# A change to a kernel

A Trainium2 kernel in Tile for eight cores. Each change is traced through the code before it is run; then its result is given, and at the end why.

## The inputs

From the reference program:

~~~python
D_MODEL = 1024
BATCH = 1
SEQ = 2048
DEPTH = 1
CHUNK = 64
EPS = 1e-6
HEAD_DV = 64
MIX_W = D_MODEL
RET_W = MIX_W // 4
GLA_W = MIX_W // 4
HG_W = MIX_W - RET_W - GLA_W
RET_HEADS = RET_W // HEAD_DV
HG_HEADS = HG_W // HEAD_DV
GLA_HEADS = GLA_W // HEAD_DV
RET_DK = 64
HG_DK = 64
GLA_DK = HEAD_DV // 2
RET_KW = RET_HEADS * RET_DK
HG_FD = HG_HEADS * HG_DK
GLA_KW = GLA_HEADS * GLA_DK
GLA_RANK = 16
GLA_GATE_NORM = 16.0
ROPE_BASE = 10000.0
D_FF = 256 * ((8 * D_MODEL // 3 + 255) // 256)
CONV_W = 3
IN_SIZES = (RET_KW, RET_KW, RET_W, RET_W,
            HG_FD, HG_FD, HG_W, HG_W,
            GLA_KW, GLA_KW, GLA_W, GLA_W, GLA_RANK)
N_IN = sum(IN_SIZES)
kernel_name = "hybrid_ret_hgrn2_gla_convffn_adaln"
_drawn_inputs = setup_float32
def setup_float32(seed: int = 0) -> dict:
    key = jax.random.key(0)
    ks = jax.random.split(key, 15)
    f32 = jnp.float32
    def nrm(k, shape, s):
        return jax.random.normal(k, shape, f32) * s
    return {
        "x": nrm(ks[0], (BATCH, SEQ, D_MODEL), 1.0),
        "c": nrm(ks[1], (BATCH, D_MODEL), 1.0),
        "w_in": nrm(ks[2], (DEPTH, D_MODEL, N_IN), D_MODEL ** -0.5),
        "w_gla_up": nrm(ks[3], (DEPTH, GLA_RANK, GLA_KW), GLA_RANK ** -0.5),
        "b_gla": nrm(ks[4], (DEPTH, GLA_KW), 0.01),
        "lb_logits": nrm(ks[5], (DEPTH, HG_FD), 0.5),
        "head_gain": 1.0 + nrm(ks[6], (DEPTH, MIX_W), 0.02),
        "w_out": nrm(ks[7], (DEPTH, MIX_W, D_MODEL), MIX_W ** -0.5),
        "w_ada": nrm(ks[8], (DEPTH, D_MODEL, 6 * D_MODEL), 0.5 * D_MODEL ** -0.5),
        "b_ada": nrm(ks[9], (DEPTH, 6 * D_MODEL), 0.01),
        "w_up": nrm(ks[10], (DEPTH, D_MODEL, 2 * D_FF), D_MODEL ** -0.5),
        "conv_w": nrm(ks[11], (DEPTH, CONV_W, 2 * D_FF), CONV_W ** -0.5),
        "conv_b": nrm(ks[12], (DEPTH, 2 * D_FF), 0.01),
        "w_down": nrm(ks[13], (DEPTH, D_FF, D_MODEL), D_FF ** -0.5),
        "final_gain": 1.0 + nrm(ks[14], (D_MODEL,), 0.02),
    }
def setup_float32(seed=0):
    import zlib
    import numpy as np
    out = dict(_drawn_inputs(seed))
    spreads = {}
    factors = {'b_gla': 25.135,
     'head_gain': 71.122,
     'b_ada': 4.607,
     'conv_b': 106.994,
     'final_gain': 22.307}
    for name, (base, spread) in spreads.items():
        noise = np.random.default_rng([zlib.crc32(name.encode()), seed]).standard_normal(out[name].shape)
        drawn = base * np.exp(spread * noise) if base else spread * noise
        out[name] = __import__('jax').numpy.asarray(drawn.astype(out[name].dtype))
    for name, factor in factors.items():
        out[name] = (out[name] * factor).astype(out[name].dtype)
    return out
def setup_inputs():
    return {k: jnp.asarray(v).astype(jnp.bfloat16) for k, v in setup_float32(0).items()}
~~~

## The kernel

This version passes the check below. Parts that the changes do not touch are left out, as marked.

~~~python
import numpy as np
import ml_dtypes
import concourse.bass as bass
import concourse.tile as tile
from contextlib import ExitStack
from concourse import mybir
from concourse.libnrt import PhysicalAddress, logical_to_physical_core_id
from concourse.kernels.custom_comms.operand import get_peer_info
BF = mybir.dt.bfloat16
F32 = mybir.dt.float32
U16 = mybir.dt.uint16
ACT = mybir.ActivationFunctionType
ALU = mybir.AluOpType
GROUPS = [list(range(8))]
P = 128
T = 256
KT = 8
DFF = 2816
EPS = 1e-6
LOGF_FLOOR = -28.0 * float(np.log(2.0))
LEVELS = (8, 16, 32, 64, 128)
def input_shard_spec():
    return {"x": (None, ("core_a", "core_b", "hbm"), None)}
def _bf(a):
    return np.ascontiguousarray(a).astype(ml_dtypes.bfloat16)
# ... lines 26 to 55 left out
            rot[p, :, 1, t] = -np.sin(ang) * sgn[:, None] * gq
            rot[p, :, 2, t] = np.cos(ang) * gk
            rot[p, :, 3, t] = -np.sin(ang) * sgn[:, None] * gk
    wt = np.zeros((8, P, 40), np.float32)
    for p in range(8):
        for r in range(8):
            if r < p:
                for t in range(2):
                    wt[p, :, r * 2 + t] = np.exp(lg[2 * t + i // 64] * 256.0 * (p - r))
                wt[p, :, 16 + r] = 1.0
            else:
                wt[p, :, 24 + r] = -30000.0
            if r == p - 1:
                wt[p, :, 32 + r] = 1.0
    return _bf(cbf), masks, _bf(rot.reshape(8, P, 4 * 2 * T)), wt
def kernel(tc, ins, outs):
    ET = mybir.EngineType
    with tc.manual_schedule(engines={ET.PE, ET.Activation, ET.DVE, ET.Pool, ET.SP}):
        _kernel(tc, ins, outs)
def _kernel(tc, ins, outs):
    nc = tc.nc
    out = outs[0]
    cbf_np, masks_np, rot_np, wt_np = _tables()
    cbf_d = nc.inline_tensor(cbf_np, name="cbf_tab")
    masks_d = nc.inline_tensor(masks_np, name="mask_tab")
    rot_d = nc.inline_tensor(rot_np, name="rot_tab")
    wt_d = nc.inline_tensor(wt_np, name="w_tab")
    w_in = ins["w_in"]
    w_up = ins["w_up"]
    w_down = ins["w_down"]
    w_out = ins["w_out"]
    w_ada = ins["w_ada"]
    SYNC = mybir.DependencyInfo(mybir.DependencyClass.Sync, mybir.DependencyReason.DATA)
    with ExitStack() as es:
        cp = es.enter_context(tc.sbuf_pool(name="cp", bufs=1))
        wp = es.enter_context(tc.sbuf_pool(name="wp", bufs=8))
        pes = ExitStack()
        ps = [pes.enter_context(tc.psum_pool(name="ps", bufs=4))]
        mes = ExitStack()
        mp = mes.enter_context(tc.sbuf_pool(name="mp", bufs=1))
        dp = mes.enter_context(tc.sbuf_pool(name="dp", bufs=2))
        cur = [mp]
        def st(shape, dt, name, tag=None):
            return cur[0].tile(shape, dt, name=name, tag=tag or name)
        def ct(shape, dt, name):
            return cp.tile(shape, dt, name=name)
        def mm(name="mmb"):
            return ps[0].tile([P, 512], F32, name=name, tag="mm")
        def acc(name="accb"):
            return ps[0].tile([P, 512], F32, name=name, tag="acc")
        def pair(name="pair"):
            return ps[0].tile([P, 2, 512], F32, name=name, tag="pair", bufs=2)
        V = nc.vector
        A = nc.scalar
        G = nc.gpsimd
        PE = nc.tensor
        S = nc.sync
        def matmul(o, l, r, start=True, stop=True, **kw):
            return PE.matmul(o, lhsT=l, rhs=r, start=start, stop=stop, **kw)
        def wchunk(name):
            return wp.tile([P, KT, 512], BF, name=name, tag="w")
        def flat(ap):
            return ap.rearrange("p a t -> p (a t)")
        def open_collective(dst):
            ces = ExitStack()
            cc = ces.enter_context(tc.collective(replica_groups=GROUPS, shared_outs=[dst], sems=1))
            return ces, cc
        def send_all(ces, cc, dst, src, pat="R p f -> S p R f"):
            (recv,) = cc.sems
            inc = cc.remote_dma_broadcast_einops(dst, src, remote_sem=recv, repeat=pat)
            cc.wait_inc(recv, inc, acquire=[dst])
            ces.close()
            return cc.last_trigger
        xt = ct([P, 2, 1024], BF, "xt")
        cb = ct([P, 640], BF, "cb")
        sm = st([80, P], BF, "sm")
        wadA = st([P, KT, 256], BF, "wadA", "wadA")
        xsrc = ins["x"][0, :, :].rearrange("(t p) d -> t p d", p=P)
        S.dma_start(out=xt[:, 0, :], in_=xsrc[0])
        A.dma_start(out=sm[0:8, :], in_=ins["c"][0, :].rearrange("(r p) -> r p", p=P))
        A.dma_start(out=cb[:, 0:128], in_=cbf_d[:, 0:128])
        A.dma_start(out=xt[:, 1, :], in_=xsrc[1])
        pid = nc.partition_id(engines=[mybir.EngineType.SP, mybir.EngineType.Activation])
        ldA = S.dma_start(out=wadA[:], in_=w_ada[0, :, bass.ds(pid * 256, 256)].rearrange("(k p) c -> p k c", p=P))
        mallA = st([P, 8, 2], F32, "mallA")
        ccA = open_collective(mallA[:])
        G.dma_start(out=sm[8:56, :], in_=ins["b_ada"][0, :].rearrange("(r p) -> r p", p=P))
        G.dma_start(out=sm[56:64, :], in_=ins["head_gain"][0, :].rearrange("(r p) -> r p", p=P))
        G.dma_start(out=sm[64:65, :], in_=ins["b_gla"][0:1, :])
        gup = st([16, P], BF, "gup")
        G.dma_start(out=gup[:], in_=ins["w_gla_up"][0, :, :])
        def load_cols(dst, src, c0, n, eng=S):
            return eng.dma_start(out=dst, in_=src[0, :, c0:c0 + n].rearrange("(k p) c -> p k c", p=P))
        walow = st([P, KT, 16], BF, "walow")
        wc = []
        def load_chunk(parts):
            w = wchunk(f"wc{len(wc)}")
            ds = [load_cols(w[:, :, d0:d0 + n], w_in, c0, n) for (d0, c0, n) in parts]
            wc.append(w)
            return ds[0]
        ident = cb[:, 0:128]
        blk64 = cb[:, 128:256]
        onesm = cb[:, 256:384]
        causal = cb[:, 384:512]
        perm = cb[:, 512:640]
        load_chunk([(0, 1536, 256)])
        eps = ct([P, 1], F32, "eps")
        V.memset(eps[:], EPS)
        onec = st([P, T], BF, "onec")
        V.memset(onec[:], 1.0)
        mhalf = ct([P, 1], F32, "mhalf")
        V.memset(mhalf[:], -0.5)
        onef = ct([P, 1], F32, "onef")
        V.memset(onef[:], 1.0)
        A.preload_act_table_set("natural_log_exp_and_others")
        cps = pair("cps")
        cpsb = cps[:, 0, :].bitcast(BF)
        PE.transpose(cpsb[:, 0:8], sm[0:8, :], ident[0:8, 0:8])
        ctx_ = st([P, 8], F32, "ct")
        cex = st([P, 8], F32, "cex")
        cact = st([P, 8], BF, "cact")
        V.tensor_copy(out=ctx_[:], in_=cpsb[:, 0:8])
        A.activation(out=cex[:], in_=cpsb[:, 0:8], func=ACT.Exp, scale=-1.0)
        V.tensor_scalar(out=cex[:], in0=cex[:], scalar1=1.0, scalar2=None, op0=ALU.add)
        V.reciprocal(out=cex[:], in_=cex[:])
        V.tensor_tensor(out=cact[:], in0=ctx_[:], in1=cex[:], op=ALU.mult)
        def mod_slice(wad, n, name):
            pt = mm()
            for c in range(n):
                for k in range(KT):
                    matmul(pt[:, c:c + 1], wad[:, k, c * P:(c + 1) * P], cact[:, k:k + 1], k == 0, k == KT - 1)
            sl = st([P, n], F32, name)
            V.tensor_copy(out=sl[:], in_=pt[:, 0:n])
            return sl
        def warm(n):
            b = mm("warm")
            for _ in range(n):
                matmul(b[:, 0:P], ident, ident)
        sq_j = st([P, 1024], BF, "sq_j", "sj")
        ssx = st([P, 4], F32, "ssx")
        rsx = st([P, 2], F32, "rsx")
        xn = st([P, 2, 1024], BF, "xn", "td")
        def rstd(dst, a, b):
            V.tensor_scalar(out=dst, in0=b, scalar1=1.0 / 1024, scalar2=EPS, op0=ALU.mult, op1=ALU.add)
            A.activation(out=dst, in_=a, func=ACT.Ln, scale=1.0 / 1024, bias=dst)
            A.activation(out=dst, in_=dst, func=ACT.Exp, scale=-0.5)
        def rms_sq(t):
            A.activation(out=sq_j[:, 0:512], in_=xt[:, t, 0:512], func=ACT.Square, accum_out=ssx[:, 2 * t:2 * t + 1])
            V.scalar_tensor_tensor(out=sq_j[:, 512:1024], in0=xt[:, t, 512:1024], scalar=1.0, in1=xt[:, t, 512:1024], op0=ALU.mult, op1=ALU.mult, accum_out=ssx[:, 2 * t + 1:2 * t + 2])
        rms_sq(0)
        rstd(rsx[:, 0:1], ssx[:, 0:1], ssx[:, 1:2])
        rms_sq(1)
        V.tensor_scalar(out=xn[:, 0, :], in0=xt[:, 0, :], scalar1=rsx[:, 0:1], scalar2=None, op0=ALU.mult)
        rstd(rsx[:, 1:2], ssx[:, 2:3], ssx[:, 3:4])
        warm(20)
        mslA = mod_slice(wadA, 2, "mslA")
        warm(8)
        trigA = send_all(*ccA, mallA[:], mslA[:])
        V.tensor_scalar(out=xn[:, 1, :], in0=xt[:, 1, :], scalar1=rsx[:, 1:2], scalar2=None, op0=ALU.mult)
        rot = st([P, 4, 2, T], BF, "rot", "tc")
        wt = ct([P, 40], F32, "wt")
        masks = st([P, 320], U16, "masks")
        first = load_cols(wc[0][:, :, 256:512], w_in, 1792, 256)
        tc.add_manual_dep(first.ins, trigA.ins.name, SYNC, reason="the exchange goes first")
        load_chunk([(0, 3072, 256)])
        load_cols(walow[:], w_in, 3840, 16)
        load_chunk([(0, 1024, 512)])
        S.dma_start(out=cb[:, 128:640], in_=cbf_d[:, 128:640])
        load_chunk([(0, 2048, 512)])
        S.dma_start(out=rot[:].rearrange("p a t c -> p (a t c)"), in_=rot_d[bass.ds(pid, 1), :, :].rearrange("a p c -> p (a c)"))
        load_chunk([(0, 0, 512)])
        load_chunk([(0, 512, 256), (256, 3328, 256)])
        S.dma_start(out=masks[:], in_=masks_d[:, :])
        S.dma_start(out=wt[:], in_=wt_d[bass.ds(pid, 1), :, :].rearrange("a p c -> p (a c)"))
        wadB = wchunk("wadB")
        S.dma_start(out=wadB[:], in_=w_ada[0, :, bass.ds(pid * 512 + 2048, 512)].rearrange("(k p) c -> p k c", p=P))
        load_chunk([(0, 768, 256), (256, 3584, 256)])
        load_chunk([(0, 2560, 512)])
        pidS = S.partition_id()
        A.preload_act_table_set("softplus")
        def warm_q(n):
            b = pair("warmq")
            for _ in range(n):
                matmul(b[:, 0, 0:P], ident, ident)
        smp = pair("smp")
        smpb = smp[:, 0, :].bitcast(BF)
        PE.transpose(smpb[:, 0:65], sm[0:65, :], ident[0:65, 0:65])
        par = ct([P, 65], F32, "par")
        V.tensor_copy(out=par[:], in_=smpb[:, 0:65])
        bada = ct([P, 48], F32, "bada")
        V.tensor_copy(out=bada[:], in_=par[:, 8:56])
        V.tensor_scalar(out=bada[:, 8:16], in0=par[:, 16:24], scalar1=1.0, scalar2=None, op0=ALU.add)
        V.tensor_scalar(out=bada[:, 32:40], in0=par[:, 40:48], scalar1=1.0, scalar2=None, op0=ALU.add)
        hgain = par[:, 56:64]
        nbg = st([P, 1], F32, "nbg")
        V.tensor_scalar(out=nbg[:], in0=par[:, 64:65], scalar1=-1.0, scalar2=None, op0=ALU.mult)
        xpb = [mm()[:].bitcast(BF).rearrange("p (k t) -> p k t", k=2 * 2, t=T) for _ in range(4)]
        for t in range(2):
            for k in range(KT):
                PE.transpose(xpb[k // 2][:, k % 2, t * P:(t + 1) * P], xn[:, t, k * P:(k + 1) * P], ident)
        warm_q(8)
        modA = st([P, 16], F32, "modA")
        V.tensor_tensor(out=modA[:], in0=mallA[:].rearrange("p r c -> p (r c)"), in1=bada[:, 0:16], op=ALU.add)
        hT = st([P, KT, T], BF, "hT", "hT")
        for k in (0, 2, 1, 3, 4, 6, 5, 7):
            if k % 4 < 2:
                V.tensor_scalar(out=hT[:, k, :], in0=xpb[k // 2][:, k % 2, :], scalar1=modA[:, 8 + k:9 + k], scalar2=modA[:, k:k + 1], op0=ALU.mult, op1=ALU.add)
            else:
                A.activation(out=hT[:, k, :], in_=xpb[k // 2][:, k % 2, :], func=ACT.Identity, scale=modA[:, 8 + k:9 + k], bias=modA[:, k:k + 1])
        def projT(bank, half, w, c0, m=P):
            for k in range(KT):
                matmul(bank[0:m, half * T:half * T + T], w[:, k, c0:c0 + m], hT[:, k, :], k == 0, k == KT - 1)
        def proj2(w, c0):
            b = mm()
            projT(b, 0, w, c0)
            projT(b, 1, w, c0 + P)
            return b
        WHF, WA, WHQ, WHI, WR, WV, WG, WHG = wc
        sp = st([P, 5, T], F32, "sp", "ta")
        sz = st([P, 4, T], F32, "sz", "tb")
        kt = st([P, 5, T], BF, "kt")
        qt = st([P, 5, T], BF, "qt")
        kd = st([P, 7, T], BF, "kd")
        qi = st([P, 7, T], BF, "qi")
        lf = sp
        cum = st([P, 5, T], F32, "cum")
        kflat = flat(kt[:])
        qflat = flat(qt[:])
        sd = [st([P, 4, 2, P], BF, f"sd{g}") for g in range(4)]
        sx = [st([P, 4, P], BF, f"sx{g}") for g in range(4)]
        sblk = st([P, 8, P], BF, "sblk", "sj")
        for g in range(1, 4):
            G.memset(sd[g][:], 0.0)
        uall = st([P, 8, 468], BF, "uall")
        for i in range(2):
            b = mm()
            for k in range(KT):
                for half in range(2):
                    c0 = i * 256 + half * P
                    matmul(b[:, half * T:half * T + T], WHF[:, k, c0:c0 + P], hT[:, k, :], k == 0 and half == 0, k == KT - 1, skip_group_check=True)
            cs = slice(2 * i, 2 * i + 2)
            A.activation(out=flat(sp[:, cs, :]), in_=b[:], func=ACT.Softplus, scale=-1.0)
            A.activation(out=flat(sz[:, cs, :]), in_=b[:], func=ACT.Softplus)
            V.tensor_scalar(out=lf[:, cs, :], in0=sp[:, cs, :], scalar1=-1.0, scalar2=LOGF_FLOOR, op0=ALU.mult, op1=ALU.max)
            for t in range(2 * i, 2 * i + 2):
                V.tensor_tensor_scan(out=cum[:, t, :], data0=onec[:], data1=lf[:, t, :], initial=0.0, op0=ALU.mult, op1=ALU.add)
        b_al = mm()
        projT(b_al, 0, walow, 0, 16)
        al = st([16, T], BF, "al")
        V.tensor_copy(out=al[:], in_=b_al[0:16, 0:T])
        b = proj2(WA, 0)
        V.tensor_copy(out=qt[:, 4, :], in_=b[:, 0:T])
        V.tensor_scalar(out=kt[:, 4, :], in0=b[:, T:2 * T], scalar1=float(32.0 ** -0.5), scalar2=None, op0=ALU.mult)
        b = mm()
        matmul(b[:, 0:T], gup[:], al[:])
        A.activation(out=sp[:, 4, :], in_=b[:, 0:T], func=ACT.Softplus, scale=-1.0, bias=nbg[:])
        A.preload_act_table_set("natural_log_exp_and_others")
        V.tensor_scalar(out=lf[:, 4, :], in0=sp[:, 4, :], scalar1=-1.0 / 16, scalar2=LOGF_FLOOR, op0=ALU.mult, op1=ALU.max)
        V.tensor_tensor_scan(out=cum[:, 4, :], data0=onec[:], data1=lf[:, 4, :], initial=0.0, op0=ALU.mult, op1=ALU.add)
        x2s = cp.tile([P, 5 * T], F32, name="dbase", tag="x2")
        def diff(w, ref, eng, nm, d=None):
            d = dp.tile([P, 5 * T], F32, name="dd" + nm, tag="dd", bufs=3) if d is None else d
            cv = cum[:].rearrange("p a (b w) -> p (a b) w", w=w)
            eng.tensor_tensor(out=d[:].rearrange("p (b w) -> p b w", w=w), in0=cv, in1=cv[:, :, ref:ref + 1].to_broadcast([P, 5 * T // w, w]), op=ALU.subtract)
            return d
        def etile():
            return dp.tile([P, 5 * T], BF, name="ee", tag="ee", bufs=2)
        A.activation(out=flat(kt[:, 0:4, :]), in_=flat(sz[:]), func=ACT.Exp, scale=-1.0)
# ... lines 324 to 329 left out
        V.tensor_copy(out=ub[:, 448:453], in_=cum[:, :, T - 1])
        V.tensor_tensor(out=ub[:, 453:458], in0=cum[:, :, T - 1], in1=ub[:, 448:453], op=ALU.subtract)
        V.memset(ub[:, 466:468], 0.0)
        def gated_q(i):
            b = proj2(WHQ, i * 256)
            sg = dp.tile([P, 512], F32, name="qsg", tag=f"t{i + 1}", bufs=1)
            A.activation(out=sg[:], in_=b[:], func=ACT.Exp, scale=-1.0)
            A.activation(out=sg[:], in_=sg[:], func=ACT.Ln, bias=onef[:])
            A.activation(out=sg[:], in_=sg[:], func=ACT.Exp, scale=-1.0)
            return b, sg
        def gated_q2(i, b, sg):
            V.tensor_tensor(out=flat(qt[:, 2 * i:2 * i + 2, :]), in0=b[:], in1=sg[:], op=ALU.mult)
        xl = {}
        def level(h, eng=V):
            d = d_lv[h]
            e = etile()
            x_ = st([P, 5, T], BF, f"xl{h}", {8: "ta", 64: "tb"}.get(h))
            dv = d[:].rearrange("p (b o w) -> p b o w", o=2, w=h)
            ev = e[:].rearrange("p (b o w) -> p b o w", o=2, w=h)
            xv = x_[:].rearrange("p a (b o w) -> p (a b) o w", o=2, w=h)
            for o, sc, src in ((0, -1.0, kflat), (1, 1.0, qflat)):
                A.activation(out=ev[:, :, o, :], in_=dv[:, :, o, :], func=ACT.Exp, scale=sc)
                sv = src.rearrange("p (b o w) -> p b o w", o=2, w=h)
                eng.tensor_tensor(out=xv[:, :, o, :], in0=sv[:, :, o, :], in1=ev[:, :, o, :], op=ALU.mult)
            xl[h] = x_
        def halves(hd):
            return slice(64 * hd, 64 * hd + 64)
        mb = masks[:, 0:128]
        mlv = {8: masks[:, 128:192], 16: masks[:, 192:256], 32: masks[:, 256:320]}
        def merge_level(dst, src, h, nh):
            dv = dst.rearrange("p a t (b o w) -> p (a t) b o w", o=2, w=h)[:, :, :, 1, :]
            sv = src.rearrange("p a (b w) -> p a b w", w=h)
            if h <= 16:
                m = mlv[h].rearrange("p (b w) -> p b w", w=h).unsqueeze(1).to_broadcast([P, nh * 2, 64 // h, h])
                V.copy_predicated(out=dv, mask=m, data=sv)
            else:
                for b in range(64 // h):
                    pp = slice(2 * h * b, 2 * h * b + h)
                    A.copy(out=dv[pp, :, b, :], in_=sv[pp, :, b, :])
        def oddcols(x_, pp, a, t, h):
            return x_[pp, a, t * P:(t + 1) * P].rearrange("p (b o w) -> p b o w", o=2, w=h)[:, :, 1, :]
        def ret_scores(hd):
            pp = halves(hd)
            b = mm()
            bv = b[:].rearrange("p (a t c) -> p a t c", a=2, t=2)
            for a in range(2):
                for t in range(2):
                    matmul(bv[:, a, t, :], kd[pp, a, t * P:(t + 1) * P], qi[pp, a, t * P:(t + 1) * P])
            V.tensor_tensor(out=sd[0][:, 2 * hd:2 * hd + 2, :, :].rearrange("p a t c -> p (a t) c"),
                            in0=b[:].rearrange("p (a c) -> p a c", c=P), in1=causal.unsqueeze(1).to_broadcast([P, 4, P]), op=ALU.mult)
            b = mm()
            for a in range(2):
                matmul(b[:, a * P:(a + 1) * P], kd[pp, a, 0:P], qi[pp, a, P:T])
            A.copy(out=flat(sx[0][:, 2 * hd:2 * hd + 2, :]), in_=b[:, 0:256])
        def hg_base(hd):
            q = pair("hgb")
            pp = halves(hd)
            for ta in range(4):
                for t in range(2):
                    i = 2 * ta + t
                    matmul(q[:, i // 4, (i % 4) * P:(i % 4 + 1) * P], kb[pp, ta, t * P:(t + 1) * P], qb[pp, ta, t * P:(t + 1) * P])
            V.copy_predicated(out=sd[1 + hd][:].rearrange("p a t c -> p (a t) c"), mask=mb.unsqueeze(1).to_broadcast([P, 8, P]),
                              data=q[:].rearrange("p n (a c) -> p (n a) c", c=P))
        def hg_level(h):
            for hd in range(2):
                pp = halves(hd)
                b = mm()
                for a in range(4):
                    for t in range(2):
                        matmul(b[:, (2 * a + t) * 64:(2 * a + t + 1) * 64], xl[h][pp, a, t * P:(t + 1) * P], oddcols(xl[h], pp, a, t, h))
                merge_level(sd[1 + hd][:], b[:].rearrange("p (a c) -> p a c", c=64), h, 4)
        def hg_x():
            for hd in range(2):
                pp = halves(hd)
                b = mm()
                for a in range(4):
                    matmul(b[:, a * P:(a + 1) * P], xl[128][pp, a, 0:P], xl[128][pp, a, P:T])
                A.copy(out=flat(sx[1 + hd][:]), in_=b[:])
        def gla_base(j):
            q = pair("glb")
            for i in range(2):
                hd = 2 * j + i
                pp = slice(32 * hd, 32 * hd + 32)
                for t in range(2):
                    matmul(q[:, i, t * 256:t * 256 + P], kb[pp, 4, t * P:(t + 1) * P], qb[pp, 4, t * P:(t + 1) * P], tile_position=(32 * hd, 0))
                matmul(q[:, i, 128:256], xl[128][pp, 4, 0:P], xl[128][pp, 4, P:T], tile_position=(32 * hd, 0))
            qv = q[:].rearrange("p a (t c) -> p (a t) c", t=2)
            V.copy_predicated(out=sd[3][:, 2 * j:2 * j + 2, :, :].rearrange("p a t c -> p (a t) c"), mask=mb.unsqueeze(1).to_broadcast([P, 4, P]), data=qv[:, :, 0:P])
            A.copy(out=sx[3][:, 2 * j:2 * j + 2, :], in_=q[:, :, 128:256])
        def gla_levels(j):
            q = pair("gll")
            for i in range(2):
                hd = 2 * j + i
                pp = slice(32 * hd, 32 * hd + 32)
                for li, h in enumerate((8, 16, 32, 64)):
                    for t in range(2):
                        matmul(q[:, i, t * 256 + li * 64:t * 256 + li * 64 + 64], xl[h][pp, 4, t * P:(t + 1) * P], oddcols(xl[h], pp, 4, t, h), tile_position=(32 * hd, 0))
            qv = q[:].rearrange("p a (t c) -> p (a t) c", t=2)
            for li, h in enumerate((8, 16, 32, 64)):
                merge_level(sd[3][:, 2 * j:2 * j + 2, :, :], qv[:, :, li * 64:li * 64 + 64], h, 2)
        gt = st([P, 8, T], BF, "gt")
        def gate(w, c0, o):
            b = proj2(w, c0)
            A.copy(out=flat(gt[:, o:o + 2, :]), in_=b[:])
        vt = st([P, 2, 1024], BF, "vt")
        def values(t, w):
            b = mm()
            for k in range(KT):
                matmul(b[:], hT[:, k, t * P:(t + 1) * P], w[:, k, :], k == 0, k == KT - 1)
            return b
        def rot_raw(b):
            raw = dp.tile([P, 512], BF, name="raw", tag="raw")
            A.copy(out=raw[:], in_=b[:])
            return raw
        def rot_mul(raw, ia, tag):
            r = dp.tile([P, 2, 2, T], BF, name="rcs", tag=tag, bufs=1)
            for i in range(2):
                V.tensor_tensor(out=flat(r[:, i, :, :]), in0=raw[:], in1=flat(rot[:, ia + i, :, :]), op=ALU.mult)
            return r
        def rot_sum(r, dst):
            b = mm()
            matmul(b[:], ident, flat(r[:, 0, :, :]), True, False)
            matmul(b[:], perm, flat(r[:, 1, :, :]), False, True)
            V.tensor_copy(out=flat(dst), in_=b[:])
# ... lines 454 to 456 left out
        A.activation(out=e[:], in_=d_end[:], func=ACT.Exp, scale=-1.0)
        V.tensor_tensor(out=flat(kd[:, 2:7, :]), in0=kflat, in1=e[:], op=ALU.mult)
# ... lines 459 to 461 left out
        V.tensor_copy(out=vt[:, 0, 256:768], in_=b0[:])
        e = etile()
        A.activation(out=e[:], in_=d_base[:], func=ACT.Exp, scale=-1.0)
        gated_q2(1, *gq1)
        kb = st([P, 5, T], BF, "kb")
        V.tensor_tensor(out=flat(kb[:]), in0=kflat, in1=e[:], op=ALU.mult)
        b1 = values(1, WHI)
        e = etile()
        A.activation(out=e[:], in_=d_base[:], func=ACT.Exp)
        V.tensor_copy(out=vt[:, 1, 256:768], in_=b1[:])
        qb = st([P, 5, T], BF, "qb", "te")
        V.tensor_tensor(out=flat(qb[:]), in0=qflat, in1=e[:], op=ALU.mult)
# ... lines 474 to 476 left out
        kdt = st([P, 2, 7, P], BF, "kdt", "wadA")
        btp = pair("btp")
        btv = [btp[:, t, :].bitcast(BF).rearrange("p (a c) -> p a c", c=P) for t in range(2)]
        for t in range(2):
# ... lines 481 to 487 left out
        d_lv[16] = diff(32, 15, G, "16")
        A.copy(out=vt[:, 0, 0:256], in_=v0[:, 0:256])
        A.copy(out=vt[:, 0, 768:1024], in_=v0[:, 256:512])
        hg_base(0)
        level(64)
        e = etile()
        A.activation(out=e[:], in_=flat(cum[:]), func=ACT.Exp)
        G.tensor_tensor(out=flat(qi[:, 2:7, :]), in0=qflat, in1=e[:], op=ALU.mult)
        v1 = values(1, WV)
        bt2 = mm()
        bt2v = bt2[:].rearrange("p (t a c) -> p t a c", t=2, a=2)
        for t in range(2):
# ... lines 500 to 502 left out
        V.tensor_copy(out=kdt[:, :, 0:2, :], in_=bt2v)
        V.tensor_copy(out=vt[:, 1, 0:256], in_=v1[:, 0:256])
        V.tensor_copy(out=vt[:, 1, 768:1024], in_=v1[:, 256:512])
        ubv = ub[:, 0:448].rearrange("p (a c) -> p a c", c=64)
        uh = mm()
        for a in range(2, 6):
            for t in range(2):
                matmul(uh[:, (a - 2) * P:(a - 1) * P], kdt[:, t, a, :], vt[:, t, a * P:(a + 1) * P], t == 0, t == 1)
        uhv = uh[:].rearrange("p (a c) -> p a c", c=P)
        for hd in range(2):
            pp = halves(hd)
            A.copy(out=ubv[pp, 2:6, :], in_=uhv[pp, :, 64 * hd:64 * hd + 64])
        mslB = mod_slice(wadB, 4, "mslB")
        V.tensor_copy(out=ub[:, 458:462], in_=mslB[:])
        V.tensor_tensor(out=ub[:, 462:466], in0=mslB[:], in1=ub[:, 458:462], op=ALU.subtract)
        ur = mm()
        for a in (6, 0, 1):
            o = ur[:, 256:512] if a == 6 else ur[:, a * P:(a + 1) * P]
            for t in range(2):
                matmul(o, kdt[:, t, a, :], vt[:, t, a * P:a * P + (256 if a == 6 else P)], t == 0, t == 1)
        for hd in range(4):
            pp = slice(32 * hd, 32 * hd + 32)
            A.copy(out=ubv[pp, 6, :], in_=ur[pp, 256 + 64 * hd:256 + 64 * hd + 64])
        urv = ur[:, 0:256].rearrange("p (a c) -> p a c", c=P)
        for hd in range(2):
            pp = halves(hd)
            V.tensor_copy(out=ubv[pp, 0:2, :], in_=urv[pp, :, 64 * hd:64 * hd + 64])
        trigU = send_all(*ccU, uall[:], ub[:])
        d_lv[32] = diff(64, 31, G, "32")
        hg_base(1)
        hg_level(8)
        bq = proj2(WR, 0)
        level(16)
        rawq = rot_raw(bq)
        wo = []
        for hf in range(2):
            w = wchunk(f"wo{hf}")
            ld = load_cols(w[:], w_out, hf * 512, 512)
            if hf == 0:
                tc.add_manual_dep(ld.ins, trigU.ins.name, SYNC, reason="the exchange goes first")
            wo.append(w)
        cvr = ct([88, 2, P], BF, "cvr")
        cwv = ins["conv_w"][0, :, :].rearrange("t (f p) -> t f p", p=P)
        S.dma_start(out=cvr[0:44, 0, :], in_=cwv[0])
        S.dma_start(out=cvr[44:88, 0, :], in_=cwv[1])
        S.dma_start(out=cvr[0:44, 1, :], in_=cwv[2])
        S.dma_start(out=cvr[44:88, 1, :], in_=ins["conv_b"][0, :].rearrange("(f p) -> f p", p=P))
        fg = ct([P, 1024], BF, "fg")
        S.dma_start(out=fg[:], in_=ins["final_gain"][:].partition_broadcast(P))
        fgq, ways = {}, {}
        for n in (64, 32):
            c = 8 * n
            fgq[n] = ct([P, c], BF, f"fgq{n}")
            for h in range(P // n):
                S.dma_start(out=fgq[n][n * h:n * h + n, :], in_=ins["final_gain"][h * c:h * c + c].partition_broadcast(n))
            ways[n] = ct([P, P], F32, f"ways{n}")
        def gate_silu(w, c0, o):
            b = proj2(w, c0)
            A.activation(out=flat(gt[:, o:o + 2, :]), in_=b[:], func=ACT.Silu)
        level(128)
        rq = rot_mul(rawq, 0, "t2")
        level(32)
        gate(WG, 256, 6)
        G.memset(sblk[:], 0.0)
        rot_sum(rk, kd[:, 0:2, :])
        lg_all = st([P, 8, 5], F32, "lg_all")
        G.tensor_tensor(out=lg_all[:], in0=uall[:, :, 448:453], in1=uall[:, :, 453:458], op=ALU.add)
        lm = st([P, 8, 5], F32, "lm")
        G.tensor_tensor(out=lm[:], in0=lg_all[:], in1=wt[:, 16:24].unsqueeze(2).to_broadcast([P, 8, 5]), op=ALU.mult)
        suf = st([P, 8, 5], F32, "suf")
        G.memset(suf[:, 6:8, :], 0.0)
        for r in range(5, -1, -1):
            G.tensor_tensor(out=suf[:, r, :], in0=suf[:, r + 1, :], in1=lm[:, r + 1, :], op=ALU.add)
        G.tensor_tensor(out=suf[:], in0=suf[:], in1=wt[:, 24:32].unsqueeze(2).to_broadcast([P, 8, 5]), op=ALU.add)
        wr = st([P, 8, 7], F32, "wr")
        G.tensor_copy(out=wr[:, :, 0:2], in_=wt[:, 0:16].rearrange("p (r t) -> p r t", t=2))
        modB = ct([P, 32], F32, "modB")
        G.tensor_tensor(out=modB[:].rearrange("p (r c) -> p r c", c=4), in0=uall[:, :, 458:462], in1=uall[:, :, 462:466], op=ALU.add)
        G.tensor_tensor(out=modB[:], in0=modB[:], in1=bada[:, 16:48], op=ALU.add)
        pu = st([P, 7, 7, 64], BF, "pu", "tc")
        def weigh(eng, r0, r1):
            eng.tensor_tensor(out=pu[:, r0:r1], in0=uall[:, r0:r1, 0:448].rearrange("p r (a c) -> p r a c", c=64),
                              in1=wr[:, r0:r1, :].unsqueeze(3).to_broadcast([P, r1 - r0, 7, 64]), op=ALU.mult)
        def rows_diag(c0, name):
            dg = st([P, KT, P], BF, name + "d", {"g1": "wadA"}.get(name))
            G.tensor_tensor(out=dg[:], in0=ident.unsqueeze(1).to_broadcast([P, KT, P]), in1=modB[:, c0:c0 + KT].unsqueeze(2).to_broadcast([P, KT, P]), op=ALU.mult)
            return dg
        def rows(dg, g):
            for hf in range(2):
                b = mm()
                matmul(b[:], onesm, dg[:, 4 * hf:4 * hf + 4, :].rearrange("p a c -> p (a c)"))
                if g is g1r:
                    A.copy(out=g[:, hf * 512:hf * 512 + 512], in_=b[:])
                else:
                    V.tensor_copy(out=g[:, hf * 512:hf * 512 + 512], in_=b[:])
        g1r = st([P, 1024], BF, "g1r", "td")
        g2r = ct([P, 1024], BF, "g2r")
        def scale_wo(eng, hf, k0, k1):
            eng.tensor_tensor(out=wo[hf][:, k0:k1, :], in0=wo[hf][:, k0:k1, :], in1=g1r[:, hf * 512:hf * 512 + 512].unsqueeze(1).to_broadcast([P, k1 - k0, 512]), op=ALU.mult)
        dg1 = rows_diag(0, "g1")
        hg_level(64)
        A.activation(out=wr[:, :, 2:7], in_=suf[:], func=ACT.Exp)
        A.preload_act_table_set("silu_and_others")
        gate_silu(WG, 0, 0)
        weigh(V, 3, 7)
        weigh(G, 0, 3)
        dg2 = rows_diag(24, "g2")
        rot_sum(rq, qi[:, 0:2, :])
        hg_level(16)
        rows(dg1, g1r)
        for k in (4, 6):
            for hf in range(2):
                scale_wo(G, hf, k, k + 2)
        for n, m in ((64, ident), (32, ways[64])):
            for h in range(P // n):
                G.tensor_tensor(out=ways[n][:, n * h:n * h + n], in0=m[:, 0:n], in1=m[:, n:2 * n], op=ALU.add)
        for n in (64, 32):
            G.tensor_scalar(out=ways[n][:], in0=ways[n][:], scalar1=1.0 / 1024, scalar2=None, op0=ALU.mult)
        hg_x()
        ret_scores(0)
        ret_scores(1)
        A.activation(out=flat(gt[:, 6:8, :]), in_=flat(gt[:, 6:8, :]), func=ACT.Silu)
        gla_base(0)
        gla_base(1)
        rows(dg2, g2r)
        gate_silu(WHG, 0, 2)
        gate_silu(WHG, 256, 4)
        A.preload_act_table_set("natural_log_exp_and_others")
        cvp = mm()
        cvb = cvp[:].bitcast(BF)
        cv = ct([P, 176], F32, "cv")
        for i in range(2):
            PE.transpose(cvb[:, i * 88:i * 88 + 88], cvr[:, i, :], ident[0:88, 0:88])
        V.tensor_copy(out=cv[:], in_=cvb[:, 0:176])
        sps = mm()
        for i, r in enumerate((3, 4, 5, 6, 0, 1, 2)):
            matmul(sps[:, 0:448], ident, flat(pu[:, r, :, :]), i == 0, i == 6)
        spv = sps[:, 0:448].rearrange("p (a c) -> p a c", c=64)
        for hd in range(2):
            pp = halves(hd)
            V.tensor_copy(out=sblk[pp, 0:6, 64 * hd:64 * hd + 64], in_=spv[pp, 0:6, :])
        for hd in range(4):
            pp = slice(32 * hd, 32 * hd + 32)
            A.copy(out=sblk[pp, 6 + hd // 2, 64 * (hd % 2):64 * (hd % 2) + 64], in_=spv[pp, 6, :])
        hg_level(32)
        gla_levels(0)
        gla_levels(1)
        for hf in range(2):
            scale_wo(V, hf, 0, 4)
        hall = ct([P, 8, 16], BF, "hall")
        ccH = open_collective(hall[:])
        pes.close()
        ps[0] = es.enter_context(tc.psum_pool(name="ps2", bufs=4, reuse_waits="tile"))
        def s_of(ot, hd):
            if ot < 2:
                g, ix = 0, 2 * hd + ot
            elif ot < 6:
                g, ix = 1 + hd, ot - 2
            else:
                g, ix = 3, 2 * (ot - 6) + hd
            return sd[g][:, ix, 0, :], sd[g][:, ix, 1, :], sx[g][:, ix, :]
        oT = st([P, 8, T], BF, "oT", "tb")
        kw = dict(skip_group_check=True)
        o_, sq_, rs_ = {}, {}, {}
        def av(i):
            o_[i] = o = mm("oq")
            for sub in range(2):
                ot = 2 * i + sub
                for hd in range(2):
                    pp = halves(hd)
                    s0, s1, sxx = s_of(ot, hd)
                    vc = ot * P + hd * 64
                    c0 = sub * T
                    matmul(o[pp, c0:c0 + P], vt[:, 0, vc:vc + 64], s0, sub == 0, False, **kw)
                    matmul(o[pp, c0 + P:c0 + T], vt[:, 1, vc:vc + 64], s1, False, False, **kw)
                    matmul(o[pp, c0 + P:c0 + T], vt[:, 0, vc:vc + 64], sxx, False, False, **kw)
        def inter(i):
            o = o_[i]
            for sub in range(2):
                ot = 2 * i + sub
                matmul(o[:, sub * T:sub * T + T], sblk[:, ot, :], qi[:, min(ot, 6), :], False, True, **kw)
            sq_[i] = dp.tile([P, 512], BF, name="osq", tag="raw")
            A.activation(out=sq_[i][:], in_=o[:], func=ACT.Square)
        def onorm1(i):
            b = acc()
            matmul(b[:], blk64, sq_[i][:])
            rs_[i] = dp.tile([P, 512], F32, name="ors", tag="dd", bufs=3)
            A.activation(out=rs_[i][:], in_=b[:], func=ACT.Ln, bias=eps[:])
            A.activation(out=rs_[i][:], in_=rs_[i][:], func=ACT.Exp, scale=-0.5)
        def onorm2(i):
            on = dp.tile([P, 512], BF, name="on", tag="ee", bufs=2)
            V.tensor_tensor(out=on[:], in0=o_[i][:], in1=rs_[i][:], op=ALU.mult)
            for ot in (2 * i, 2 * i + 1):
                V.scalar_tensor_tensor(out=oT[:, ot, :], in0=on[:, (ot % 2) * T:(ot % 2) * T + T], scalar=hgain[:, ot:ot + 1], in1=gt[:, ot, :], op0=ALU.mult, op1=ALU.mult)
        yo = {}
        def outproj(t, k0, k1):
            for hf in range(2):
                if (t, hf) not in yo:
                    yo[t, hf] = acc() if t else mm("yo0")
                if k0 == k1 or (k0 == 0 and not t):
                    matmul(yo[t, hf][:], ident, xt[:, t, hf * 512:hf * 512 + 512], True, False)
                for k in range(k0, k1):
                    matmul(yo[t, hf][:], oT[:, k, t * P:(t + 1) * P], wo[hf][:, k, :], False, k == KT - 1)
        av(0)
        inter(0)
        av(1)
        inter(1)
        onorm1(0)
        outproj(1, 0, 0)
        av(2)
        inter(2)
        onorm1(1)
        av(3)
        onorm2(0)
        inter(3)
        onorm1(2)
        onorm2(1)
        onorm1(3)
        outproj(1, 0, 2)
        outproj(0, 0, 2)
        onorm2(2)
        outproj(1, 2, 4)
        outproj(0, 2, 4)
        onorm2(3)
        outproj(1, 4, 6)
        outproj(1, 6, 8)
        x2 = cp.tile([P, 2, 1024], BF, name="x2", tag="x2")
        ss2 = ct([P, 4], F32, "ss2")
        rs2 = ct([P, 2], F32, "rs2")
        sq_j = st([P, 1024], BF, "sq_jb", "sj")
        xn2 = st([P, 2, 1024], BF, "xn2", "ta")
        h2 = ct([P, KT, T + 2], BF, "h2")
        hal = ct([P, KT, 2], BF, "hal")
        def norm2_sq(t, hf):
            A.activation(out=sq_j[:, hf * 512:hf * 512 + 512], in_=yo[t, hf][:], func=ACT.Square, accum_out=ss2[:, 2 * t + hf:2 * t + hf + 1])
        def keep(t, hf):
            V.tensor_copy(out=x2[:, t, hf * 512:hf * 512 + 512], in_=yo[t, hf][:])
        def norm2(t):
            rstd(rs2[:, t:t + 1], ss2[:, 2 * t + 1:2 * t + 2], ss2[:, 2 * t:2 * t + 1])
            A.activation(out=xn2[:, t, 640:1024], in_=x2[:, t, 640:1024], func=ACT.Identity, scale=rs2[:, t:t + 1])
            V.tensor_scalar(out=xn2[:, t, 0:640], in0=x2[:, t, 0:640], scalar1=rs2[:, t:t + 1], scalar2=None, op0=ALU.mult)
        def second_t(t, nd):
            bb = [acc()[:].bitcast(BF).rearrange("p (k c) -> p k c", c=P) for _ in range(2)]
            for k in range(KT):
                g = 0 if k < nd else 1
                PE.transpose(bb[g][:, k, :], xn2[:, t, k * P:(k + 1) * P], ident)
            return bb
        def second_e(t, nd, bb):
            for k in range(KT):
                dst = h2[:, k, 2 + t * P:2 + (t + 1) * P]
                if k < nd:
                    V.tensor_scalar(out=dst, in0=bb[0][:, k, :], scalar1=modB[:, 16 + k:17 + k], scalar2=modB[:, 8 + k:9 + k], op0=ALU.mult, op1=ALU.add)
                else:
                    A.activation(out=dst, in_=bb[1][:, k, :], func=ACT.Identity, scale=modB[:, 16 + k:17 + k], bias=modB[:, 8 + k:9 + k])
        norm2_sq(1, 0)
        keep(1, 1)
        norm2_sq(1, 1)
        keep(1, 0)
        norm2(1)
        outproj(0, 4, 8)
        bb1 = second_t(1, 5)
        norm2_sq(0, 0)
        keep(0, 1)
        second_e(1, 5, bb1)
        V.tensor_copy(out=hal[:], in_=h2[:, :, T:T + 2])
        trigH = send_all(*ccH, hall[:], flat(hal[:]))
        norm2_sq(0, 1)
        keep(0, 0)
        norm2(0)
        mes.close()
        fp = es.enter_context(tc.sbuf_pool(name="fp", bufs=1, reuse_waits="tile"))
        cur[0] = fp
        dp = es.enter_context(tc.sbuf_pool(name="dp2", bufs=2, reuse_waits="tile"))
        at = st([P, 22, T], BF, "at")
        sq_j = st([P, 1024], BF, "sq_j2")
        wdp = st([P, 22, 1024], BF, "wdn")
        wu = []
        def load_up(c):
            w = wchunk(f"wu{c}")
            ld = load_cols(w[:, :, 0:256], w_up, c * 256, 256)
            if c == 0:
                tc.add_manual_dep(ld.ins, trigU.ins.name, SYNC, reason="the exchange goes first")
            load_cols(w[:, :, 256:512], w_up, DFF + c * 256, 256)
            wu.append(w)
        for c in range(6):
            load_up(c)
        for c in range(11):
            ld = S.dma_start(out=wdp[:, 2 * c:2 * c + 2, :], in_=w_down[0, c * 256:(c + 1) * 256, :].rearrange("(k p) c -> p k c", p=P))
            if c == 0:
                tc.add_manual_dep(ld.ins, trigH.ins.name, SYNC, reason="the exchange goes first")
            if c in (3, 5):
                load_up(6 + c // 5)
        for c in range(8, 11):
            load_up(c)
        every = st([P, 8, 1024], BF, "every")
        QS = ((0, 64), (64, 32), (96, 32))
        everyq = [st([P, 8, 8 * n], BF, f"everyq{q}") for q, (_, n) in enumerate(QS)]
        TA, TB = 1, 0
        yb = {}
        def y(t, hf):
            return yb[t, hf][:]
        def down(t, hf, f0, f1):
            if f0 == 0:
                yb[t, hf] = acc("yb")
                matmul(y(t, hf), ident, x2[:, t, hf * 512:hf * 512 + 512], True, False)
            for f in range(f0, f1):
                matmul(y(t, hf), at[:, f, t * P:(t + 1) * P], wdp[:, f, hf * 512:hf * 512 + 512], False, f == 21)
        def down_q(q, f0, f1):
            t0, n = QS[q]
            if f0 == 0:
                yb[q] = acc("yq")
            tk = slice(TB * P + t0, TB * P + t0 + n)
            for f in range(f0 - (f0 == 0), f1):
                for h in range(P // n):
                    cs = slice(h * 8 * n, h * 8 * n + 8 * n)
                    l, r = (ident[:, t0:t0 + n], x2[:, TB, cs]) if f < 0 else (at[:, f, tk], wdp[:, f, cs])
                    matmul(yb[q][n * h:n * h + n, 0:8 * n], l, r, f < 0, f == 21, skip_group_check=True, tile_position=(0, n * h))
        def up(b, w, gate, f, lo, hi):
            c0 = gate * 256 + (f % 2) * P
            for k in range(KT):
                matmul(b[:, lo:hi], w[:, k, c0:c0 + P], h2[:, k, lo:hi], k == 0, k == KT - 1)
        def tap2(b, f):
            a_ = dp.tile([P, T], F32, name="cva", tag="cva", bufs=4)
            A.activation(out=a_[:], in_=b[:, 2:T + 2], func=ACT.Identity, scale=cv[:, 88 + f:89 + f], bias=cv[:, 132 + f:133 + f])
            return a_
        def taps01(b, f, a_):
            V.scalar_tensor_tensor(out=a_[:], in0=b[:, 1:T + 1], scalar=cv[:, 44 + f:45 + f], in1=a_[:], op0=ALU.mult, op1=ALU.add)
            o_ = dp.tile([P, T], BF, name="cvo", tag="cvo", bufs=4)
            V.scalar_tensor_tensor(out=o_[:], in0=b[:, 0:T], scalar=cv[:, f:f + 1], in1=a_[:], op0=ALU.mult, op1=ALU.add)
            return o_
        def glu(f, val, gat):
            sg = dp.tile([P, T], BF, name="sg", tag="sg", bufs=2)
            A.activation(out=sg[:], in_=gat[:], func=ACT.Silu)
            V.tensor_tensor(out=at[:, f, :], in0=sg[:], in1=val[:], op=ALU.mult)
# ... lines 837 to 839 left out
        for f in range(2):
            for gate in range(2):
                early[f, gate] = mm()
                up(early[f, gate], wu[f // 2], gate, f, P + 2, T + 2)
            if f == 1:
# ... lines 845 to 857 left out
        for f in range(20):
            w = wu[f // 2]
            bs = []
            for gate in range(2):
                if f < 2:
                    b = early[f, gate]
                else:
                    b = acc() if f == 2 else mm()
                    up(b, w, gate, f, 0, T + 2)
                bs.append(b)
# ... lines 868 to 882 left out
        def up_part(f, t):
            b = mm()
            for gate in range(2):
                c0 = gate * 256 + (f % 2) * P
                for k in range(KT):
                    matmul(b[:, gate * 256:gate * 256 + P + 2], wu[f // 2][:, k, c0:c0 + P], h2[:, k, t * P:t * P + P + 2], k == 0, k == KT - 1)
            return b
        def conv_part(f, b):
            r = []
            for gate in range(2):
                g, c0 = gate * 22 + f, gate * 256
                a_ = dp.tile([P, T], F32, name="cva", tag="cva", bufs=4)[:, 0:P]
                A.activation(out=a_, in_=b[:, c0 + 2:c0 + P + 2], func=ACT.Identity, scale=cv[:, 88 + g:89 + g], bias=cv[:, 132 + g:133 + g])
                r.append(a_)
            for gate in range(2):
                g, c0 = gate * 22 + f, gate * 256
                o_ = dp.tile([P, T], BF, name="cvo", tag="cvo", bufs=4)[:, 0:P]
# ... lines 900 to 903 left out
        def glu_part(f, t, val, gat):
            sg = dp.tile([P, T], BF, name="sg", tag="sg", bufs=2)[:, 0:P]
            A.activation(out=sg, in_=gat, func=ACT.Silu)
            V.tensor_tensor(out=at[:, f, t * P:t * P + P], in0=sg, in1=val, op=ALU.mult)
        def late(t, first=None):
            parts = [up_part(f, t) for f in (20, 21)]
            c20 = conv_part(20, parts[0])
            if first is not None:
                glu(*first)
            c21 = conv_part(21, parts[1])
            glu_part(20, t, *c20)
            glu_part(21, t, *c21)
        late(TA, prev)
        for hf in range(2):
            down(TA, hf, 18, 19)
        down_q(0, 0, 4)
        for hf in range(2):
            down(TA, hf, 19, 20)
        down_q(0, 4, 8)
        for hf in range(2):
# ... lines 924 to 930 left out
        def finish_tile():
            for hf in range(2):
                cs = slice(hf * 512, hf * 512 + 512)
                A.activation(out=sq_j[:, cs], in_=y(TA, hf), func=ACT.Square, accum_out=ss3[:, hf:hf + 1])
                if hf == 0:
                    V.tensor_tensor(out=pre[:], in0=y(TA, hf), in1=fg[:, cs], op=ALU.mult)
            rs = rs3[:, 0:1]
            V.tensor_scalar(out=rs, in0=ss3[:, 0:1], scalar1=1.0 / 1024, scalar2=EPS, op0=ALU.mult, op1=ALU.add)
            V.scalar_tensor_tensor(out=rs, in0=ss3[:, 1:2], scalar=1.0 / 1024, in1=rs, op0=ALU.mult, op1=ALU.add)
            G.tensor_tensor(out=rs, in0=rs, in1=mhalf[:], op=ALU.pow)
            A.activation(out=fin[:, 0:512], in_=pre[:], func=ACT.Identity, scale=rs)
            V.scalar_tensor_tensor(out=fin[:, 512:1024], in0=y(TA, 1), scalar=rs, in1=fg[:, 512:1024], op0=ALU.mult, op1=ALU.mult)
        def finish_sq(q):
            c = 8 * QS[q][1]
            A.activation(out=sq_j[:, 0:c], in_=yb[q][:, 0:c], func=ACT.Square, accum_out=ss3[:, 2 + q:3 + q])
            preq = dp.tile([P, 512], BF, name="preq", tag="preq", bufs=3)[:, 0:c]
            V.tensor_tensor(out=preq, in0=yb[q][:, 0:c], in1=fgq[c // 8][:], op=ALU.mult)
            return preq
        def finish_q(q, preq):
            n = QS[q][1]
            b = mm()
            rs = rs3[:, 1 + q:2 + q]
            matmul(b[:, 0:1], ways[n][:], ss3[:, 2 + q:3 + q])
            A.activation(out=rs, in_=b[:, 0:1], func=ACT.Ln, bias=eps[:])
            A.activation(out=rs, in_=rs, func=ACT.Exp, scale=-0.5)
            c = 3 * n
            A.activation(out=finq[q][:, 0:c], in_=preq[:, 0:c], func=ACT.Identity, scale=rs)
            V.tensor_scalar(out=finq[q][:, c:8 * n], in0=preq[:, c:8 * n], scalar1=rs, scalar2=None, op0=ALU.mult)
# ... lines 959 to 975 left out
        def rows_of(q):
            t0, n = QS[q]
            return out[0, :, :].rearrange("(r t) (h d) -> h t r d", t=T, d=8 * n)[:, TB * P + t0:TB * P + t0 + n]
        def store_own(q):
            o = rows_of(q)
            S.dma_start(out=o[:, :, 0, :], in_=finq[q][:])
        def store_part(eng, q, h):
            n = QS[q][1]
            eng.dma_start(out=rows_of(q)[h][:, 1:8, :], in_=everyq[q][n * h:n * h + n, 1:8, :])
# ... lines 985 to 1025 left out
def _core(arm, logical):
    node = arm.node_id_4
    return PhysicalAddress.from_phys(logical_to_physical_core_id(logical, node), node_id=node)
~~~

## The check

Each version is built for the chip and then run in the instruction-level simulator with its race detector on. The run must end, and the outputs must be finite and agree with the reference within bounds. A version can fail by a data race, a semaphore race, a deadlock, NaN or inf, wrong values, a read of memory that it has not written, or a refusal by the build. The simulator fills memory that was never written with NaN and refuses most reads of bytes that still belong to an earlier tile. Tile gives a tile its slot at its first write; tiles of one tag take their slots in the order in which the code first writes them, while other ready work may be reordered; a deadlock over slots is found when the kernel is built. The race detector takes semaphore waits and drains, with what follows from them, as order. Queue order serves between TensorE's matmuls and transposes, except in the row-tile case below; on another engine it does not order a compute instruction's write after an earlier compute instruction's read, whatever the distance. It also counts as data races, when nothing orders them, two engines on one PSUM bank and 32-partition quadrant, reads included; two matmuls from different row tiles of one tiling mode into one bank and quadrant; and two Pool instructions in which different Q7 cores both read or both write the same 16 partitions, the cores being counted from each operand's start partition. A wait on an engine's compute instruction covers its earlier compute instructions. Most reads of SBUF or PSUM bytes last written under another tensor's name are refused, padding included.

## Change 1, to the kernel above

~~~diff
--- before.py
+++ after.py
@@ -168,8 +168,8 @@
         onef = ct([P, 1], F32, "onef")
         V.memset(onef[:], 1.0)
         A.preload_act_table_set("natural_log_exp_and_others")
-        cps = pair("cps")
-        cpsb = cps[:, 0, :].bitcast(BF)
+        cps = mm("cps")
+        cpsb = cps[:].bitcast(BF)
         PE.transpose(cpsb[:, 0:8], sm[0:8, :], ident[0:8, 0:8])
         ctx_ = st([P, 8], F32, "ct")
         cex = st([P, 8], F32, "cex")
@@ -624,7 +624,12 @@
         A.activation(out=flat(gt[:, 6:8, :]), in_=flat(gt[:, 6:8, :]), func=ACT.Silu)
         gla_base(0)
         gla_base(1)
+        hg_level(32)
         rows(dg2, g2r)
+        gla_levels(0)
+        gla_levels(1)
+        for hf in range(2):
+            scale_wo(V, hf, 0, 4)
         gate_silu(WHG, 0, 2)
         gate_silu(WHG, 256, 4)
         A.preload_act_table_set("natural_log_exp_and_others")
@@ -643,12 +648,7 @@
             V.tensor_copy(out=sblk[pp, 0:6, 64 * hd:64 * hd + 64], in_=spv[pp, 0:6, :])
         for hd in range(4):
             pp = slice(32 * hd, 32 * hd + 32)
-            A.copy(out=sblk[pp, 6 + hd // 2, 64 * (hd % 2):64 * (hd % 2) + 64], in_=spv[pp, 6, :])
-        hg_level(32)
-        gla_levels(0)
-        gla_levels(1)
-        for hf in range(2):
-            scale_wo(V, hf, 0, 4)
+            V.tensor_copy(out=sblk[pp, 6 + hd // 2, 64 * (hd % 2):64 * (hd % 2) + 64], in_=spv[pp, 6, :])
         hall = ct([P, 8, 16], BF, "hall")
         ccH = open_collective(hall[:])
         pes.close()
~~~

### Trace

1. Hunks in order.
 - `cps = mm("cps")`, `cpsb = cps[:].bitcast(BF)`: the first PSUM tile leaves tag "pair" (2 slots of 2 banks) for tag "mm" (4 slots of 1 bank).
 - After `gla_base(1)`: `hg_level(32)` goes in front of `rows(dg2, g2r)`; `gla_levels(0)`, `gla_levels(1)` and both `scale_wo(V, hf, 0, 4)` go after it, ahead of the WHG gates.
 - The four sblk copies of `spv[pp, 6, :]` go from A to V; the old block is removed.

2. Shape of cps. `mm` gives [128, 512] F32, which bitcasts to [128, 1024] bf16. `cpsb[:, 0:8]` is written by the transpose of `sm[0:8, :]`, eight 2-byte elements, so four whole words. Both readers take exactly `cpsb[:, 0:8]`; nothing unwritten is read. V and A read one bank, but as one tensor, which Tile orders.

3. Do the mm slots still turn over early on? First writes go cps slot 0, warm(20) 1, mslA's `pt` 2, warm(8) 3, then xpb0..xpb3 in 0..3. xpb0 waits for `V.tensor_copy(out=ctx_[:]...)` and the Exp, both ahead of it. xpb2 waits for the copy of `pt` to `sl`, which does not need xpb. warm tiles have no reader; their successors are PE writes, and both sides use all 128 rows, so TensorE queue order serves. The transpose of `sm[0:8, :]` uses few rows, but its readers lie between it and xpb0. No cycle.

4. Later rotation. From the fifth mm tile on, each waits for an earlier mm tile to be released; cps alters that only at the start. Tag pair loses its first tile, so smp starts it. Space stays 4 + 2·2 = 8 banks, since `acc` is not used before `ps2`.

5. Is everything hg_level(32) reads ready? `xl[32]` comes from `level(32)`, issued before `gate(WG, 256, 6)`. `hg_base(0)`, `hg_base(1)`, levels 8, 64 and 16 precede it in both versions, so the write order into sd[1] and sd[2] is the same. With h=32 the copies cover rows 0..31 with columns 32..63 for b=0, and rows 64..95 with columns 96..127 for b=1. The order among writers of these bytes has not moved.

6. gla_levels. It reads xl[8], xl[16], xl[32], xl[64] and sd[3] after both gla_base calls. Pair order remains glb0, glb1, gll0, gll1, with only mm tiles between. gll0 waits for the V and A reads of glb0, which stand ahead on their queues. Within one tile, i=0 and i=1 write different banks, so the row tiles 32·hd never share a bank. Does an early xl read end too soon for a reused slot? The next users of "ta" and "tb" are xn2 and oT, written only after av.

7. scale_wo on V for k 0..4. `rows(dg1, g1r)` fills g1r on A, and G already scales k 4..8, so wo has been requested; the load waits on trigU, issued long before. V blocking there holds up nothing that trigU needs. The k ranges 0..4 and 4..8 are disjoint.

8. Mm order in the moved stretch: ret_scores tiles, hg32 two, dg2 rows two, gates two, cvp, sps. Each waits on a reader earlier in the code: cvp waits for the first hg32 tile's A copies, sps for the second's; the gates wait for those before. dg2 is built on G earlier. No reader depends on a later matmul.

9. Activation tables. Moved A.copy calls now run with silu_and_others loaded; the Trainium skill's ScalarE page says copy is filler in every set. Both Silu gates still precede the natural-log preload.

10. sblk on V. Input is one PSUM operand [32, 64], output bf16 SBUF, legal for VectorE. For hd=3: partitions 96..127, tile 7, columns 64..127. The 64-partition copies write tiles 0..5 only, so no overlap; `G.memset(sblk[:], 0.0)` precedes. The sps bank now has PE and V only.

11. Pool change. If tag order decides placement, ps2's first "mm" tiles may now cover other old banks; the printed code does not fix this. `reuse_waits="tile"` makes them wait for earlier tiles' users, all issued before. `av` starts with `sub == 0`, which clears the bank in quadrants 0-1 for hd=0 and 2-3 for hd=1, so leftover bits do not matter.

12. Weighing. No fault is found; left-out lines 324-329 and others hold nothing that decides here. The riskiest new access is gla_levels and hg_level(32) reading xl earlier, closed by `level(32)` before `gate(WG, 256, 6)`; next is bank reuse by ps2, closed by its tile waits. The forecast is a pass.

Verdict before the run: it passes the check (chance of passing: 88 in 100).

### Result

The version passed the check.

## Why change 1 passed

A near version deadlocked:

~~~text
concourse.bass_interp.DeadlockException: Deadlock detected!
Core 0, ins I-1059, BassTilePoolBoundary (release boundary of pool ps) from kernel.py::651 deadlocked waiting for instruction I-1100, InstTensorCopy from kernel.py::709 to complete in instruction I-1059
Core 0, ins I-1059, BassTilePoolBoundary (release boundary of pool ps) from kernel.py::651 deadlocked waiting for instruction I-1099, InstTensorCopy from kernel.py::709 to complete in instruction I-1059
Core 0, ins I-1059, BassTilePoolBoundary (release boundary of pool ps) from kernel.py::651 deadlocked waiting for instruction I-5032, BassTileRelease from test.py::544 to start in instruction I-1059
[cut]
~~~

From that version to this one:

~~~diff
--- before.py
+++ after.py
@@ -647,4 +647,7 @@
             pp = halves(hd)
             V.tensor_copy(out=sblk[pp, 0:6, 64 * hd:64 * hd + 64], in_=spv[pp, 0:6, :])
+        for hd in range(4):
+            pp = slice(32 * hd, 32 * hd + 32)
+            V.tensor_copy(out=sblk[pp, 6 + hd // 2, 64 * (hd % 2):64 * (hd % 2) + 64], in_=spv[pp, 6, :])
         hall = ct([P, 8, 16], BF, "hall")
         ccH = open_collective(hall[:])
@@ -705,7 +708,4 @@
         av(1)
         inter(1)
-        for hd in range(4):
-            pp = slice(32 * hd, 32 * hd + 32)
-            A.copy(out=sblk[pp, 6 + hd // 2, 64 * (hd % 2):64 * (hd % 2) + 64], in_=spv[pp, 6, :])
         onorm1(0)
         outproj(1, 0, 0)
~~~

The easiest place to break is `pes.close()`, because `sps` belongs to the old pool `ps` and its last readers are the copies of `spv` into `sblk`. In the passing version all of them, including the four `V.tensor_copy(... in_=spv[pp, 6, :])`, stand before `pes.close()`, so every user of the tile is issued before the pool's release boundary.

The near version put those four copies, as `A.copy`, after `inter(1)`, beyond `pes.close()`. For the data this was early enough: `inter(i)` reads `sblk[:, ot, :]` with `ot` 2i and 2i+1, so columns 6 and 7 are first read in `inter(3)`. For the pool it was too late. The message shows I-1059, the release boundary of `ps` at `pes.close()`, waiting for I-1099 and I-1100, the InstTensorCopy of that moved line, to complete. The printed part of the message does not show what holds the copies; likely they stand behind the boundary in the order that `manual_schedule` keeps.

The deciding rule comes from the message: the boundary waits for the last users of the pool's tiles, so none of these may stand behind work that itself waits for them. `reuse_waits="tile"` on `ps2` does not lift this. Moving the copies from A to V is also legal, as VectorE reads PSUM.

On a chip. No chip run of this version is shown, and a pass in the simulator leaves that open.

The trace in hindsight. The forecast was right. Step 11 decided it with "wait for earlier tiles' users, all issued before", though it did not name the `spv` copies, and step 12 ranked this behind the `xl` reads.

Step 8 is false in "cvp waits for the first hg32 tile's A copies, sps for the second's". The order is two hg32 tiles, two dg2 rows, two gates, `cvp`, `sps`. If the four slots are handed on in turn, `cvp` waits for the first dg2 row tile and `sps` for the second, both read by `V.tensor_copy`; the gates wait for the hg32 tiles.

Step 6 lists `sd[3]` among what `gla_levels` reads; `merge_level` has it as its destination, so it is written there.

Step 12 guessed in "left-out lines 324-329 and others hold nothing that decides here". Step 11's placement premise was conditional. The pass shows only that neither led to a failure in the simulator.

To carry over. When a change moves the readers of a PSUM tile near the close of its pool, check that the tile's last reader still stands before the `close()`, even if the data is only needed later.
